# A change to a kernel

A Trainium2 kernel in raw Bass. Each change is traced through the code before it is run; then its result is given, and at the end why.

## The inputs

From the reference program:

~~~python
D_MODEL = 1024
BATCH = 1
SEQ = 256
DEPTH = 1
HEAD_DIM = 64
FOX_HEADS = 8
NSA_HEADS = 8
NSA_KV_HEADS = 2
CMP_BLOCK = 32
CMP_STRIDE = 16
CMP_HIDDEN = 256
SLC_BLOCK = 64
SLC_TOPK = 16
WINDOW = 512
Q_BLOCK = 128
N_GROUPS = 4
EXPERTS_PER_GROUP = 4
N_EXPERTS = N_GROUPS * EXPERTS_PER_GROUP
TOP_K_IN_GROUP = 2
D_EXPERT = 512
RMS_EPS = 1e-6
NEG_INF = -1e30
FORCE_SCORE = 1e4
FOX_W = FOX_HEADS * HEAD_DIM
NSA_W = NSA_HEADS * HEAD_DIM
NSA_KV_W = NSA_KV_HEADS * HEAD_DIM
IN_COLS = (FOX_W, FOX_W, FOX_W, FOX_HEADS,
           NSA_W, NSA_KV_W, NSA_KV_W, NSA_KV_W, NSA_KV_W, NSA_KV_W, NSA_KV_W, 3 * NSA_HEADS,
           D_MODEL, D_MODEL)
D_IN = sum(IN_COLS)
DEPTH_2 = 2
EXPAND = 2
MIX_WIDTH = EXPAND * D_MODEL
HG_WIDTH = MIX_WIDTH // 2
HG_HEAD_DIM = 128
HG_HEADS = HG_WIDTH // HG_HEAD_DIM
HG_CHUNK = 64
ATT_WIDTH = MIX_WIDTH - HG_WIDTH
ATT_HEAD_DIM = 64
ATT_HEADS = ATT_WIDTH // ATT_HEAD_DIM
ATT_KV_HEADS = max(1, ATT_HEADS // 8)
WINDOW_2 = 128
def setup_inputs(seed=0):
    out = dict(first_inputs(seed))
    for name, value in second_inputs(seed + 1).items():
        if name != "x":
            out[name + "_2"] = value
    return out
def setup_inputs(seed=0):
    import zlib
    import numpy as np
    out = dict(_drawn_inputs(seed))
    spreads = {}
    factors = {'norm_mix_g': 3.344,
     'fox_q_g': 8.0,
     'fox_k_g': 8.0,
     'nsa_q_g': 8.0,
     'nsa_k_g': 8.0,
     'cmp_k_pos': 3.819,
     'b_group': 22.898,
     'b_router': 30.946,
     'lb_param_2': 50.584,
     'sinks_2': 21.055,
     'cmp_v_pos': 5.132,
     'norm_ffn_g': 3.996,
     'g_pre_2': 4.814,
     'g_post_2': 7.105,
     'g_head_2': 7.11}
    for name, (base, spread) in spreads.items():
        noise = np.random.default_rng([zlib.crc32(name.encode()), seed]).standard_normal(out[name].shape)
        drawn = base * np.exp(spread * noise) if base else spread * noise
        out[name] = jnp.asarray(drawn.astype(out[name].dtype))
    for name, factor in factors.items():
        out[name] = (out[name] * factor).astype(out[name].dtype)
    return out
~~~

## The kernel

This version passes the check below. Parts that the changes do not touch are left out, as marked.

~~~python
from contextlib import ExitStack
import numpy as np
import concourse.bass as bass
from concourse import mybir
# ... lines 5 to 10 stand in the diff
S = 256
TT = S // P
D = 1024
KT = D // P
HD = 64
PAIRS = 4
EPS = 1e-6
NEG = -1e30
# ... lines 19 to 23 left out
SWA_PAIRS = 8
LB_FLOOR = 1e-20
# ... lines 26 to 31 stand in the diff
N_PANELS = PN_L2 + LAYERS * L2_PANELS
Z5 = 288
PRM = {}
# ... lines 35 to 39 left out
    _n += _w
PRM_W = _n
# ... lines 42 to 51 stand in the diff
    def __init__(self, sem, scope, off, back=0):
        self.sem, self.scope, self.off, self.back = sem, scope, off, back
    def prev(self):
        return Token(self.sem, self.scope, self.off, 1)
class Later:
    def __init__(self):
        self.token = None
# ... lines 59 to 63 left out
class Program:
# ... lines 65 to 73 left out
    def op(self, eng, fn, waits=()):
        token = self.count(eng, 1)
        self.scope.items.setdefault(eng, []).append((fn, list(waits), eng, 1))
        return token
    def dma(self, eng, fn, sem, waits=()):
        if sem not in self.sems:
            self.sems[sem] = self.ctx.enter_context(self.nc.semaphore("dma_" + sem))
        token = self.count(sem, 16)
# ... lines 82 to 157 left out
    def emit_if(self, eng, item, known):
# ... lines 159 to 161 left out
        own = [sem for sem, by in item.count.items() if by and (sem == eng or (eng == "sp" and sem.startswith("slot")))]
# ... lines 163 to 172 left out
        return any(self.uses(x, eng) if isinstance(x, Scope) else True for x in scope.items.get(eng, []))
def build(nc, panels, x_in, prm_in, lay_in, post_in, c0_in, c1_in, c2_in, out):
    ctx = ExitStack()
    with ctx:
        def sb(name, cols, dt=F32, parts=P):
            return ctx.enter_context(nc.sbuf_tensor(name, [parts, cols], dt))
        p = Program(nc, ctx)
# ... lines 180 to 186 stand in the diff
        zin = sb("zin", TT * ZB)
# ... lines 188 to 201 stand in the diff
        free = {b: [] for b in range(8)}
        def bank_waits(*bs):
            return [t for b in bs for t in free[b]]
        def tt(out_, a, b, op, waits=(), eng="dve"):
            f = V if eng == "dve" else G
            return p.op(eng, lambda *i: f.tensor_tensor(out_, a, b, op), waits)
        def ts(out_, a, s1, s2, op0, op1, waits=(), eng="dve"):
# ... lines 209 to 212 left out
        def stt(out_, a, s1, b, op0, op1, waits=()):
            return p.op("dve", lambda *i: V.scalar_tensor_tensor(out_, a, s1, b, op0, op1), waits)
        def red(out_, a, op, waits=()):
            return p.op("dve", lambda *i: V.tensor_reduce(out_, a, AX, op), waits)
        def copy(out_, a, waits=(), eng="dve"):
            if eng == "act":
                return p.op("act", lambda *i: A.activation(out_, a, ACT.Copy), waits)
            f = V if eng == "dve" else G
            return p.op(eng, lambda *i: f.tensor_copy(out_, a), waits)
        def act(out_, a, func, waits=(), **kw):
            return p.op("act", lambda *i: A.activation(out_, a, func, **kw), waits)
        def memz(ap, waits=(), eng="pool"):
            f = V if eng == "dve" else G
            return p.op(eng, lambda *i: f.memset(ap, 0.0), waits)
        def mms(triples, waits=()):
            def run(*i):
                for o, l, r, s0, s1 in triples:
                    last = T.matmul(o, l, r, start=s0, stop=s1)
                return last
            return p.op("pe", run, waits)
        def transposes(pairs, waits=()):
# ... lines 234 to 238 left out
        def bc(ap, n):
            return ap.unsqueeze(len(ap.shape)).to_broadcast(list(ap.shape) + [n])
# ... lines 241 to 244 left out
        slot_free = [[] for _ in range(RING)]
        pos = [0]
        def load_panel(index):
            s = pos[0] % RING
            pos[0] += 1
            dst = slot_ap[s]
            t = p.dma("sp", lambda *i: nc.sync.dma_start(
                dst, panels[index(*i)] if callable(index) else panels[index]), f"slot{s}", slot_free[s])
            return dst, t, s
        def k512(ap):
            return ap.rearrange("p (k n) -> p k n", k=8)
        def k1024(ap):
            return ap.rearrange("p (k n) -> p k n", k=4)
        def fm(ap, k):
# ... lines 259 to 265 stand in the diff
            for g in list(between):
                if next(g, "end") == "end":
                    between.remove(g)
# ... lines 269 to 293 stand in the diff
            t = ts(out_, ss, 1.0 / n, EPS, ALU.mult, ALU.add, waits)
            e = minus_half[0:out_.shape[0], :]
# ... lines 296 to 299 left out
        def norm_transpose(src_tokens, gain, dst_waits):
            ss, rs = stat[:, 0:2], stat[:, 2:4]
            t1 = [act(scr[:, a * D:(a + 1) * D], x3[:, a, :], ACT.Square, [*src_tokens, *dst_waits],
                      accum_out=ss[:, a:a + 1]) for a in range(TT)]
            t2 = rstd(rs, ss, D, t1)
            t3 = [ts(scr[:, a * D:(a + 1) * D], x3[:, a, :], rs[:, a:a + 1], None, ALU.mult, None, [t2, t1[a]])
                  for a in range(TT)]
            outs = []
            for b in range(4):
                q = 4 + b
# ... lines 310 to 319 stand in the diff
        t_prm = p.dma("act", lambda *i: A.dma_start(prm[:, :], prm_in), "prm")
        t_c1 = p.dma("act", lambda *i: A.dma_start(cst[:, 0:C1_W], c1_in), "cst")
# ... lines 322 to 326 left out
        def c1(name):
            return cst[:, C1[name][0]:C1[name][1]]
# ... lines 329 to 351 stand in the diff
            ss = stat[:, 32:32 + n].rearrange("p (a h) -> p a h", a=TT)
            t = tt(sq, view, view, ALU.mult, waits)
            t = red(ss, sq, ALU.add, [t])
            t = rstd(ss, ss, HD, [t])
# ... lines 356 to 363 stand in the diff
                t1 = transposes([(ps[:, b + i, f * S + a * P:f * S + (a + 1) * P],
                                  z3[:, a, col + (2 * i + f) * P:col + (2 * i + f + 1) * P], P)
                                 for f in range(2) for a in range(TT)], [*waits, *bank_waits(b + i)])
                t2 = ts(buf[:, i * 512:(i + 1) * 512], ps[:, b + i, :], gain, HD ** -0.5, ALU.mult, ALU.mult, [t1])
# ... lines 368 to 370 left out
        def k_side(dst, col, npair, gain, b, t):
            outs = []
            per = min(npair, 2)
            for i in range((npair + 1) // 2):
                t1 = transposes([(ps[:, b + i, f * S + a * P:f * S + (a + 1) * P],
                                  z3[:, a, col + (2 * i + f) * P:col + (2 * i + f + 1) * P], P)
                                 for f in range(per) for a in range(TT)], [t, *bank_waits(b + i)])
                for e in range(2):
                    rows = slice(e * HD, (e + 1) * HD)
                    d4 = dst[rows, 2 * i * 512:(2 * i + per) * 512].rearrange("p (f e t) -> p f e t", f=per, e=2)
                    t2 = ts(d4[:, :, e, :], ps[rows, b + i, 0:per * S].rearrange("p (f t) -> p f t", f=per),
# ... lines 382 to 386 left out
        ntri = c1("ntri")
# ... lines 388 to 394 stand in the diff
            k2 = k.rearrange("p (e t) -> p e t", e=2)
# ... lines 396 to 407 left out
            t = mms(m, [*waits, *bank_waits(2, 3)])
            sc = s_buf[:, j * 768:(j + 1) * 768]
            old = s_users[j]
            if forget:
                ts_ = []
                for a, lo, n in ((1, 0, S), (0, 512, P)):
                    for e in range(2):
# ... lines 415 to 420 stand in the diff
            b0 = 192 + 32 * j
# ... lines 422 to 424 left out
            m0 = red(mx[:, 0:2], sc[:, 512:768].rearrange("p (e t) -> p e t", e=2), ALU.max, ts_)
            if sink is not None:
                mx2 = mx.rearrange("p (a e) -> p a e", a=2)
                sk = sink.unsqueeze(1).to_broadcast([P, 2, 2])
                m0 = tt(mx2, mx2, sk, ALU.max, [m0, m1])
                x1 = tt(ex.rearrange("p (a e) -> p a e", a=2), sk, mx2, ALU.subtract, [m0])
            t = ts(ng_, mx, -1.0, None, ALU.mult, None, [m0, m1])
            last = []
# ... lines 433 to 445 left out
        def turn(job):
            j = job["j"]
            sc = s_buf[:, j * 768:(j + 1) * 768]
            t = transposes([(bank(4, 2)[:, i * P:(i + 1) * P], sc[:, i * P:(i + 1) * P], P) for i in range(6)],
                           [*job["probs"], *bank_waits(4, 5)])
# ... lines 451 to 454 left out
        def values(job, v, waits, evac):
# ... lines 456 to 464 left out
            t = mms(m, [job["pt"], *waits, *bank_waits(b)])
            pt_users[j] = [t]
            free[b] = evac(o, job["rec_ap"].rearrange("p (a e) -> p a e", a=2), [t, job["rec"]])
        t_fox = []
        fox = {}
        def fox_evac(pr):
            def evac(o, rec, w):
                e = tt(z3[:, :, ZFQ + pr * P:ZFQ + (pr + 1) * P].rearrange("p a (e d) -> p a e d", e=2), o,
                       bc(rec, HD), ALU.mult, w)
                t_fox.append(e)
                return [e]
            return evac
        jobs = []
        for pr in range(PAIRS):
            jobs.append((
                lambda pr=pr: scores(lambda a: buf_a[:, pr * S + a * P:pr * S + (a + 1) * P],
                                     fox_k[:, pr * 512:(pr + 1) * 512], fox["sides"], c1("causal"),
                                     forget=(2 * pr,)),
# ... lines 483 to 485 left out
        nsa = {"first": [], "last": []}
        def nsa_dst(r):
            return z3[:, :, ZNQ + r * P:ZNQ + (r + 1) * P].rearrange("p a (e d) -> p a e d", e=2)
# ... lines 489 to 495 stand in the diff
                    nsa["first"].append(e2)
                else:
                    e2 = tt(tmp, o, bc(f, HD), ALU.mult, [e1, *nsa["last"][-1:]])
                    nsa["last"].append(tt(nsa_dst(r), nsa_dst(r), tmp, ALU.add, [e2, *nsa["first"]]))
                return [e2]
            return evac
        for branch, kk, zv in ((1, slc_k, ZVS), (2, win_k, ZVW)):
# ... lines 503 to 509 stand in the diff
        def pipeline(jobs):
# ... lines 511 to 519 left out
        kv2 = buf_c[:, 0:1024].rearrange("p (c g t) -> p c g t", c=2, g=2)
# ... lines 521 to 527 stand in the diff
            cp = []
            for c in range(2):
                zc = (ZKC, ZVC)[c]
                t = transposes([(ps[:, 7, a * P:(a + 1) * P], z3[:, a, zc:zc + P], P) for a in range(TT)],
                               [*done_z[4], *bank_waits(7)])
# ... lines 533 to 551 left out
            for c in range(2):
                w, ready, s = load_panel(PN_CMP + c)
                w1 = w.rearrange("p (m n) -> p m n", m=16)
                t = mms([(ps[0:64, 7, 0:256], blk[c][:, m, :, :].rearrange("p g n -> p (g n)"), w1[:, m, :],
                          m == 0, m == 15) for m in range(16)], [ready, *bt[c], *bank_waits(7)])
# ... lines 557 to 582 left out
            t1 = transposes([(ps[0:64, 7, 0:64], kcn, 64)], [t1, *bank_waits(7)])
# ... lines 584 to 587 left out
            t = mms([(ps[:, 7, (a * 4 + r) * 64:(a * 4 + r + 1) * 64], buf_b[:, r * S + a * P:r * S + (a + 1) * P],
                      kc_bd, True, True) for a in range(TT) for r in range(PAIRS)], [*t_kc, *bank_waits(7)])
# ... lines 590 to 605 left out
            for a in range(TT):
                t = transposes([(ps[0:64, 7, r * P:(r + 1) * P], sc[:, (a * 4 + r) * 64:(a * 4 + r + 1) * 64], P)
                                for r in range(PAIRS)], [t_pc, *bank_waits(7)])
# ... lines 609 to 611 left out
                yield
# ... lines 613 to 624 stand in the diff
            tq = head_norm(heads(ZFQ, 8), 8, done_z[0])
# ... lines 626 to 636 left out
            t1 = ts(lx, lx, 0.0, None, ALU.min, None, [t])
# ... lines 638 to 642 left out
            t = mms([(ps[:, 6, 0:8], ntri[:, 0:P], lf2[:, 0:8], True, True),
                     (ps[:, 6, 8:16], ntri[:, P:2 * P], lf2[:, 0:8], True, False),
                     (ps[:, 6, 8:16], ntri[:, 0:P], lf2[:, 8:16], False, True)], [t_lf, *bank_waits(6)])
# ... lines 646 to 652 left out
        def nsa_sides():
# ... lines 654 to 657 left out
            ts_ = head_norm(heads(ZKS, 2), 2, done_z[4])
# ... lines 659 to 663 left out
        def block1_between():
            yield from fox_sides()
# ... lines 666 to 678 stand in the diff
        for n in range(4):
            def to_gate(b, src, t, n=n):
# ... lines 681 to 731 stand in the diff
            e = tt(xs, xs, ps[:, 4 + b, :], ALU.add, [t])
            free[4 + b] = [e]
# ... lines 734 to 741 stand in the diff
            return stat[:, at[0] - n:at[0]]
# ... lines 743 to 745 left out
        free[0] = [t]
# ... lines 747 to 754 left out
        first = c1("first").unsqueeze(1).to_broadcast([P, TT, 4])
# ... lines 756 to 797 left out
        t1 = ts(over, ps[:, 1, 8:12], -1.0, -float(P), ALU.mult, ALU.add, [t])
        free[1] = [t1]
        t1 = ts(over, over, 0.0, None, ALU.max, None, [t1])
        most = small(1)
        t1 = red(most, over, ALU.max, [t1])
# ... lines 803 to 817 left out
        def moe(chunk, waits):
# ... lines 819 to 914 left out
            for a in range(TT):
                for h in range(2):
                    b = 2 * a + h
                    t = mms([(ps[:, b, :], selT[:, g * S + a * P:g * S + (a + 1) * P],
                              rows_out[:, g * D + h * 512:g * D + (h + 1) * 512], g == 0, g == 3)
                             for g in range(4)], [e4, e5, *t_selT, *bank_waits(b)])
# ... lines 921 to 925 left out
        t_x2 = moe(0, t_x1)
        keep = pos[0]
        p.begin_if(flag[0:1, 0:1], [t_flag])
        t_x2 = moe(1, t_x2)
# ... lines 930 to 947 left out
        t_l3 = tt(kf_l, e_l, fl_l, ALU.subtract, [t_l2])
# ... lines 949 to 958 stand in the diff
        for s in range(RING):
            slot_free[s] = [*slots_pre[s], carry_slot[s]]
        x_old = [*t_x2, *carry_x]
# ... lines 962 to 988 stand in the diff
            u1, u2 = (x.rearrange("p (a h d) -> p a h d", a=TT, h=n) for x in (t1, t2))
# ... lines 990 to 1003 left out
        swa = {"out": []}
        def swa_evac(r):
            def evac(o, rec, w):
                e = tt(zb3[:, :, ZQA + r * P:ZQA + (r + 1) * P].rearrange("p a (e d) -> p a e d", e=2), o,
                       bc(rec, HD), ALU.mult, w)
                swa["out"].append(e)
                return [e]
# ... lines 1011 to 1035 left out
        Q, K, FG = gates[:, 0:2048], gates[:, 2048:4096], buf_d[:, :]
# ... lines 1037 to 1039 left out
        for j in range(2):
# ... lines 1041 to 1045 left out
            def f_evac(b, src, t, j=j):
# ... lines 1047 to 1050 left out
                for i in range(2):
                    r = slice(c + i * S, c + (i + 1) * S)
                    t_f.setdefault(j, []).append(ts(FG[:, r], FG[:, r], one_m[:, h + i:h + i + 1],
                                                    floor_[:, h + i:h + i + 1], ALU.mult, ALU.add, [e1]))
# ... lines 1055 to 1062 stand in the diff
            return Q[:, j * 1024:(j + 1) * 1024]
        def k_of(j):
# ... lines 1065 to 1067 left out
        def level(j, lv):
            r, q, k, f = rec_[j], q_of(j), k_of(j), FG[:, j * 1024:(j + 1) * 1024]
            b = 2 + 2 * j
            t = mms([(ps[:, b + n // 4, (n % 4) * P:(n % 4 + 1) * P], k[:, n * P:(n + 1) * P],
                      q[:, n * P:(n + 1) * P], True, True) for n in range(8)],
                    [*r["q"], *r["k"], *bank_waits(b, b + 1)])
# ... lines 1074 to 1092 left out
        def cross(j):
            b = 2 + j
            t = mms([(ps[:, b, h * P:(h + 1) * P], k_of(j)[:, h * S:h * S + P], q_of(j)[:, h * S + P:(h + 1) * S],
                      True, True) for h in range(4)], [*rec_[j]["q"], *rec_[j]["k"], *bank_waits(b)])
# ... lines 1097 to 1099 left out
        def hgrn_values(j):
            m0, m1 = [], []
# ... lines 1102 to 1109 left out
            t = mms(m0 + m1, [rec_[j]["cross"], *rec_[j]["am"], *t_i, *bank_waits(b, b + 1)])
            for a in range(TT):
                e = act(zb3[:, a, ZI + j * 512:ZI + (j + 1) * 512], ps[:, b + a, :], ACT.Copy, [t])
# ... lines 1113 to 1128 stand in the diff
                for j in range(2):
                    level(j, lv)
# ... lines 1131 to 1144 left out
            t = red(ss, sq, ALU.add, [t])
            t = rstd(ss, ss, P, [t])
# ... lines 1147 to 1180 stand in the diff
              for b in range(4)]
        t2 = red(sst, ssb.rearrange("p (a h) -> p a h", a=TT), ALU.add, t1)
        t2 = rstd(rst, sst, D, [t2])
        t_x3 = []
        for b in range(4):
            a, h = b // 2, b % 2
            tmp = scr[:, b * 512:(b + 1) * 512]
            xs = x_tok[:, b * 512:(b + 1) * 512]
            e = stt(tmp, ps[:, 4 + b, :], rst[:, a:a + 1], post[:, h * 512:(h + 1) * 512], ALU.mult, ALU.mult,
                    [t2, t1[b], t_post])
# ... lines 1191 to 1196 stand in the diff
        t = p.dma("sp", lambda *i: nc.sync.dma_start(out.rearrange("o (a p) d -> p (o a) d", p=P), x3), "out", t_x3)
        p.fence("sp", [t])
        block = ctx.enter_context(nc.Block())
        @block.sync
        def _(_e):
            p.emit("sp")
        @block.tensor
        def _(_e):
            p.emit("pe")
        @block.vector
        def _(_e):
            p.emit("dve")
        @block.scalar
        def _(_e):
            p.emit("act")
# ... lines 1212 to 1217 stand in the diff
    ident = np.eye(P, dtype=f)
    ntri = -(s <= np.arange(S)[None, :]).astype(f)
    def by_query(fn):
        k2, k1 = np.arange(S)[None, :], np.arange(P)[None, :]
# ... lines 1222 to 1230 stand in the diff
        dist = (s + a * P) - (n * 16 + 31)
        ok = (dist >= 0) & (n < N_CMP)
        for r in range(PAIRS):
            for g in range(2):
# ... lines 1235 to 1241 stand in the diff
    t = np.arange(P)[None, :]
# ... lines 1243 to 1250 left out
def lay_out(x):
# ... lines 1252 to 1254 left out
    fq, fk, fv, ff, nq, kc, vc, ks, vs, kw, vw, ng, ga, gb = np.split(w, cuts, axis=1)
    nq = nq.reshape(D, 2, 4, HD).transpose(0, 2, 1, 3).reshape(D, 512)
    ng = ng.reshape(D, 2, 4, 3).transpose(0, 3, 2, 1).reshape(D, 24)
    mixed = np.concatenate([kw, vw, ff, ng, np.zeros((D, 512 - Z5), w.dtype)], 1)
    def cols(m):
        n = m.shape[1] // 512
        return list(m.reshape(KT, P, n, 512).transpose(2, 1, 0, 3).reshape(n, P, PANEL))
# ... lines 1262 to 1273 stand in the diff
    for l in range(LAYERS):
        w2 = g["w_in_2"][l]
# ... lines 1276 to 1282 stand in the diff
        pan += rows(wo[1024:].reshape(2, 8, HD, D).transpose(1, 0, 2, 3).reshape(1024, D))
# ... lines 1284 to 1321 left out
~~~

## The check

Each version is built for the chip and then run in the instruction-level simulator with its race detector on. The run must end, and the outputs must be finite and agree with the reference within bounds. A version can fail by a data race, a semaphore race, a deadlock, NaN or inf, wrong values, a read of memory that it has not written, or a refusal by the build. The simulator fills memory that was never written with NaN and refuses most reads of bytes that still belong to an earlier tile.

## Change 1, to the kernel above

~~~diff
--- before.py
+++ after.py
@@ -5,6 +5,7 @@
 from concourse.alu_op_type import AluOpType as ALU
 ACT = mybir.ActivationFunctionType
 F32 = mybir.dt.float32
+F32R = mybir.dt.float32r
 U32 = mybir.dt.uint32
 AX = mybir.AxisListType.X
 P = 128
@@ -26,6 +27,8 @@
 LEVELS = 8
 RING = 3
 PANEL = 4096
+PIECE = 512
+PIECES = 5
 PN_Z, PN_GATE, PN_CMP, PN_FOX_UP, PN_NSA_UP, PN_OUT, PN_MOE = 0, 6, 10, 12, 13, 14, 16
 PN_L2 = PN_MOE + 3 * N_EXP
 L2_PANELS = 17
@@ -42,10 +45,10 @@
 PL = {"g_pre": (0, 8), "g_head": (8, 136), "sinks": (136, 152)}
 PL_IN = 152
 PL_W = PL_IN + 3 * 8
-ZB = 4352
-C1 = {"ntri": (0, 256), "causal": (256, 1024), "alibi": (1024, 4096), "cmp": (4096, 4608), "any": (4608, 4610),
-      "first": (4610, 4614), "slot": (4614, 4742)}
-C1_W = 4742
+ZB = 3328
+C1 = {"ntri": (0, 256), "causal": (256, 1024), "dist": (1024, 1792), "cmp": (1792, 2304), "any": (2304, 2306),
+      "first": (2306, 2310), "slot": (2310, 2438)}
+C1_W = 2438
 C2 = {"band": (0, 768), "cos": (768, 832), "sin": (832, 896), "level": (896, 896 + LEVELS * P)}
 C2_W = 896 + LEVELS * P
 class Token:
@@ -180,7 +183,10 @@
         V, A, T, G = nc.vector, nc.scalar, nc.tensor, nc.gpsimd
         ring = sb("ring", RING * PANEL)
         x_tok = sb("x_tok", TT * D)
-        hT = sb("hT", KT * S)
+        op_hi = sb("op_hi", KT * S, F32R)
+        op_lo = sb("op_lo", KT * S, F32R)
+        w_hi = sb("w_hi", PIECES * PIECE, F32R)
+        w_lo = sb("w_lo", PIECES * PIECE, F32R)
         ident = sb("ident", P)
         prm = sb("prm", PRM_W)
         cst = sb("cst", max(C1_W, C2_W))
@@ -188,14 +194,13 @@
         gates = sb("gates", 16 * S)
         buf_a = sb("buf_a", 1024)
         buf_b = sb("buf_b", 1024)
-        keys = sb("keys", 3072)
+        keys = sb("keys", 2560)
         buf_c = sb("buf_c", 2048)
         buf_d = sb("buf_d", 2048)
         s_buf = sb("s_buf", 2 * 768)
         pt_buf = sb("pt_buf", 2 * 768)
         scr = sb("scr", 2048)
         stat = sb("stat", 1024)
-        s_extra = sb("s_extra", 1024)
         ps = ctx.enter_context(nc.psum_tensor("ps", [P, 8, 512], F32))
         def bank(b, n=1):
             return ps[:, b, :] if n == 1 else ps[:, b:b + n, :].rearrange("p a b -> p (a b)")
@@ -259,7 +264,7 @@
             return ap.rearrange("p (k t) -> p k t", k=k)
         def tm(ap):
             return ap.rearrange("p (a n) -> p a n", a=TT)
-        hT3 = fm(hT[:, :], KT)
+        hi3, lo3 = fm(op_hi[:, :], KT), fm(op_lo[:, :], KT)
         x3 = tm(x_tok[:, :])
         between = []
         def fill():
@@ -269,25 +274,72 @@
         def fill_all():
             while between:
                 fill()
-        def proj_token(panel, n, waits, evac):
-            w, ready, s = panel
+        def split(hi, lo, src, waits):
+            t1 = act(hi, src, ACT.Copy, waits)
+            return [t1, tt(lo, src, hi.bitcast(F32), ALU.subtract, [t1, *waits])]
+        def three(o, l, r, start, stop):
+            return [(o, l[0], r[0], start, False), (o, l[0], r[1], False, False), (o, l[1], r[0], False, stop)]
+        def operand(lo_col, n):
+            return op_hi[:, lo_col:lo_col + n], op_lo[:, lo_col:lo_col + n]
+        plan = []
+        current = []
+        parts = []
+        piece_free = [[] for _ in range(PIECES)]
+        n_piece = [0]
+        def ahead(n):
+            while len(parts) < n and (current or plan):
+                if not current:
+                    index, cols = plan.pop(0)
+                    w, ready, s = load_panel(index)
+                    if cols == PIECE:
+                        views = [w[:, i * PIECE:(i + 1) * PIECE] for i in range(PANEL // PIECE)]
+                    else:
+                        views = [k512(w)[:, k, 0:cols] for k in range(KT)]
+                    current.extend((v, ready, s, cols) for v in views)
+                v, ready, s, cols = current.pop(0)
+                b = n_piece[0] % PIECES
+                n_piece[0] += 1
+                hi, lo = (x[:, b * PIECE:b * PIECE + cols] for x in (w_hi, w_lo))
+                done = split(hi, lo, v, [ready, *piece_free[b]])
+                slot_free[s] = done[1:]
+                parts.append((hi, lo, done, b))
+        def take():
+            ahead(PIECES)
+            two = [parts.pop(0), parts.pop(0)]
+            def used(t):
+                for x in two:
+                    piece_free[x[3]] = [t]
+            return [(x[0], x[1]) for x in two], [t for x in two for t in x[2]], used
+        def proj_token(n, waits, evac):
             toks = []
-            for a in range(TT):
-                t = mms([(ps[:, a, 0:n], hT3[:, k, a * P:(a + 1) * P], k512(w)[:, k, 0:n], k == 0, k == KT - 1)
-                         for k in range(KT)], [ready, *waits, *bank_waits(a)])
-                free[a] = evac(a, ps[:, a, 0:n], t)
-                toks.append(t)
-                slot_free[s] = [t]
-                fill()
+            for i in range(KT // 2):
+                w, ready, used = take()
+                for a in range(TT):
+                    m = []
+                    for j in range(2):
+                        k = 2 * i + j
+                        x = (hi3[:, k, a * P:(a + 1) * P], lo3[:, k, a * P:(a + 1) * P])
+                        m += three(ps[:, a, 0:n], x, w[j], k == 0, k == KT - 1)
+                    t = mms(m, [*ready, *waits, *(bank_waits(a) if i == 0 else [])])
+                    if i == KT // 2 - 1:
+                        free[a] = evac(a, ps[:, a, 0:n], t)
+                        toks.append(t)
+                used(t)
+                if i % 2:
+                    fill()
             return toks
-        def proj_feature(panel, waits, evac):
-            w, ready, s = panel
+        def proj_feature(waits, evac):
             for b in range(2):
-                t = mms([(ps[:, b, f * S:(f + 1) * S], k512(w)[:, k, (2 * b + f) * P:(2 * b + f + 1) * P],
-                          hT3[:, k, :], k == 0, k == KT - 1) for f in range(2) for k in range(KT)],
-                        [ready, *waits, *bank_waits(b)])
+                for f in range(2):
+                    w, ready, used = take()
+                    m = []
+                    for k in range(KT):
+                        c = slice(k % 4 * P, (k % 4 + 1) * P)
+                        w_k = tuple(x[:, c] for x in w[k // 4])
+                        m += three(ps[:, b, f * S:(f + 1) * S], w_k, (hi3[:, k, :], lo3[:, k, :]), k == 0, k == KT - 1)
+                    t = mms(m, [*ready, *waits, *(bank_waits(b) if f == 0 else [])])
+                    used(t)
                 free[b] = evac(b, ps[:, b, :], t)
-                slot_free[s] = [t]
                 fill()
             return t
         def rstd(out_, ss, n, waits):
@@ -310,10 +362,13 @@
                 t = transposes([(ps[:, q, f * S + a * P:f * S + (a + 1) * P],
                                  scr[:, a * D + (2 * b + f) * P:a * D + (2 * b + f + 1) * P], P)
                                 for f in range(2) for a in range(TT)], [*t3, *bank_waits(q)])
-                t = tt(hT3[:, 2 * b:2 * b + 2, :], ps[:, q, :].rearrange("p (f t) -> p f t", f=2),
-                       bc(gain[:, 2 * b:2 * b + 2], S), ALU.mult, [t, *dst_waits])
-                free[q] = [t]
-                outs.append(t)
+                his = [act(hi3[:, 2 * b + f, :], ps[:, q, f * S:(f + 1) * S], ACT.Copy, [t, *dst_waits],
+                           scale=gain[:, 2 * b + f:2 * b + f + 1]) for f in range(2)]
+                los = [stt(lo3[:, 2 * b + f, :], ps[:, q, f * S:(f + 1) * S], gain[:, 2 * b + f:2 * b + f + 1],
+                           hi3[:, 2 * b + f, :].bitcast(F32), ALU.mult, ALU.subtract, [*his, *dst_waits])
+                       for f in range(2)]
+                free[q] = los
+                outs += his + los
             return outs
         t_x = p.dma("act", lambda *i: A.dma_start(x3, x_in.rearrange("o (a p) d -> p (o a) d", p=P)), "x")
         t_id = p.dma("act", lambda *i: A.dma_start(ident[:, :], c0_in), "ident")
@@ -329,23 +384,25 @@
         def c2(name):
             return cst[:, C2[name][0]:C2[name][1]]
         fox_k = keys[:, 0:2048]
-        slc_k = keys[:, 2048:2560]
-        win_k = keys[:, 2560:3072]
-        t_zk = memz(keys[:, :])
+        win_k = keys[:, 2048:2560]
+        slc_k = zin[:, TT * 2848:TT * 2848 + 512]
+        memz(keys[:, :])
+        t_zk = memz(slc_k)
         p.fence("pe", [t_id])
         p.fence("dve", [t_prm])
+        plan += [(i, PIECE if i != 2 else Z5) for i in range(PN_CMP)]
         t_h = norm_transpose([t_x], prmc("g_mix"), [])
         z3 = zin[:, 0:TT * 2848].rearrange("p (a n) -> p a n", a=TT)
         ZFQ, ZFK, ZFV, ZNQ, ZKC, ZVC, ZKS, ZVS, ZKW, ZVW, ZFF, ZNG = (
             0, 512, 1024, 1536, 2048, 2176, 2304, 2432, 2560, 2688, 2816, 2824)
         done_z = {}
-        def z_panel(n, at_):
+        def z_panel(n):
             cols = 512 if n < 5 else Z5
             def to_z(a, src, t, n=n, cols=cols):
                 e = copy(z3[:, a, n * 512:n * 512 + cols], src, [t], "act" if a == 0 else "dve")
                 done_z.setdefault(n, []).append(e)
                 return [e]
-            proj_token(load_panel(at_), cols, t_h, to_z)
+            proj_token(cols, t_h, to_z)
         def head_norm(view, heads, waits):
             n = TT * heads
             sq = scr[:, 0:n * HD].rearrange("p (a h d) -> p a h d", a=TT, h=heads)
@@ -356,8 +413,6 @@
             return tt(view, view, bc(ss, HD), ALU.mult, [t])
         def heads(col, n):
             return z3[:, :, col:col + n * HD].rearrange("p a (h d) -> p a h d", h=n)
-        def transpose_pair(dst, src, b, waits):
-            pass
         def q_side(col, buf, gain, b, waits):
             outs = []
             for i in range(2):
@@ -388,7 +443,7 @@
         cq = stat[:, 112:128].rearrange("p (a h) -> p a h", a=TT)
         o_tok = {}
         job_no = [0]
-        def scores(q, k, waits, bias, forget=None, sink=None):
+        def scores(q, k, waits, bias, forget=None, sink=None, slopes=None):
             j = job_no[0] % 2
             job_no[0] += 1
             job = {"j": j}
@@ -415,6 +470,9 @@
                         r = slice(lo + e * n, lo + (e + 1) * n)
                         ts_.append(stt(sc[:, r], bank(2, 2)[:, r], cq[:, a, forget[0] + e:forget[0] + e + 1],
                                        bias[:, r], ALU.add, ALU.add, [t, fox["cum"], *old]))
+            elif slopes:
+                ts_ = [stt(sc[:, lo:lo + n], bias[:, lo:lo + n], slopes[e], bank(2, 2)[:, lo:lo + n], ALU.mult,
+                           ALU.add, [t, *old]) for e, lo, n in ((0, 0, S), (1, S, S), (0, 512, P), (1, 640, P))]
             else:
                 ts_ = [tt(sc, bank(2, 2)[:, 0:768], bias, ALU.add, [t, *old])]
             free[2] = free[3] = [ts_[-1]]
@@ -489,7 +547,7 @@
         def nsa_evac(r, branch):
             def evac(o, rec, w):
                 f = stat[:, 256 + 8 * branch:260 + 8 * branch].rearrange("p (a e) -> p a e", a=2)
-                tmp = s_extra[:, 0:256].rearrange("p (a e d) -> p a e d", a=2, e=2)
+                tmp = buf_c[:, 1216:1472].rearrange("p (a e d) -> p a e d", a=2, e=2)
                 e1 = tt(f, rec, nsa["gates"][:, :, branch, 2 * r:2 * r + 2], ALU.mult, [*w, nsa["t_gates"]])
                 if branch == 1:
                     e2 = tt(nsa_dst(r), o, bc(f, HD), ALU.mult, [e1])
@@ -503,7 +561,7 @@
             for r in range(PAIRS):
                 jobs.append((
                     lambda r=r, kk=kk: scores(lambda a: buf_b[:, r * S + a * P:r * S + (a + 1) * P], kk,
-                                                     nsa["sides"], c1("alibi")[:, r * 768:(r + 1) * 768]),
+                                             nsa["sides"], c1("dist"), slopes=[slope(e, r) for e in range(2)]),
                     lambda job, r=r, zv=zv, branch=branch: values(
                         job, lambda kt, e: z3[:, kt, zv + e * HD:zv + (e + 1) * HD],
                         [*done_z[4], *done_z[5]], nsa_evac(r, branch))))
@@ -521,7 +579,7 @@
         blk = [buf_d[:, c * 1024:(c + 1) * 1024].rearrange("p (m g n) -> p m g n", m=16, g=2) for c in range(2)]
         kc_bd = buf_c[:, 1024:1088]
         vc_bd = buf_c[0:64, 1088:1216]
-        tmp_n = s_extra[:, :]
+        tmp_n = buf_c[:, 1472:1984]
         def compression():
             t_blk0 = memz(buf_d[:, :], t_fox)
             t_z = memz(buf_c[:, 1024:1216])
@@ -613,12 +671,12 @@
             for a in range(TT):
                 t = mms([(ps[:, 7, r * P:(r + 1) * P], pct[:, (a * 4 + r) * P:(a * 4 + r + 1) * P], vc_bd, True, True)
                          for r in range(PAIRS)], [*t_p, *t_vc, *bank_waits(7)])
-                e = tt(tmp_n[:, 512:1024].rearrange("p (h d) -> p h d", h=8),
+                e = tt(tmp_n.rearrange("p (h d) -> p h d", h=8),
                        ps[:, 7, :].rearrange("p (h d) -> p h d", h=8), bc(fc3[:, a, :], HD), ALU.mult,
                        [t, t_fc, *nsa["last"][-1:]])
                 free[7] = [e]
                 dst = z3[:, a, ZNQ:ZNQ + 512]
-                e = tt(dst, dst, tmp_n[:, 512:1024], ALU.add, [e, *nsa["first"]])
+                e = tt(dst, dst, tmp_n, ALU.add, [e, *nsa["first"]])
                 nsa["last"].append(e)
                 yield
         def fox_sides():
@@ -666,13 +724,13 @@
             yield from pipeline(jobs[:PAIRS])
             between.append(compression())
             yield from pipeline(jobs[PAIRS:])
-        z_panel(0, 0)
-        z_panel(1, 1)
-        z_panel(5, 2)
+        z_panel(0)
+        z_panel(1)
+        z_panel(5)
         between.append(block1_between())
-        z_panel(2, 3)
-        z_panel(3, 4)
-        z_panel(4, 5)
+        z_panel(2)
+        z_panel(3)
+        z_panel(4)
         between.append(nsa_sides())
         g3 = fm(gates[:, :], 16)
         t_gate = {}
@@ -681,51 +739,64 @@
                 e = act(gates[:, (4 * n + 2 * b) * S:(4 * n + 2 * b + 2) * S], src, ACT.Sigmoid, [t])
                 t_gate.setdefault(n // 2, []).append(e)
                 return [e]
-            proj_feature(load_panel(PN_GATE + n), [], to_gate)
-        def turn_512(dst, col, waits, b):
+            proj_feature([], to_gate)
+        def turn_512(at_, col, waits, b):
             outs = []
             for i in range(2):
                 t1 = transposes([(ps[:, b + i, f * S + a * P:f * S + (a + 1) * P],
                                   z3[:, a, col + (2 * i + f) * P:col + (2 * i + f + 1) * P], P)
                                  for f in range(2) for a in range(TT)], [*waits, *bank_waits(b + i)])
-                t2 = copy(dst[:, i * 512:(i + 1) * 512], ps[:, b + i, :], [t1], "act" if i else "dve")
-                free[b + i] = [t2]
-                outs.append(t2)
+                t2 = split(*operand(at_ + i * 512, 512), ps[:, b + i, :], [t1])
+                free[b + i] = t2
+                outs += t2
             return outs
-        def up(panel, src, waits, which):
-            w, ready, s = panel
-            outs = []
+        def up(at_, waits, which):
+            outs, mixed, products = [], [], []
             for i in range(4):
                 b = i % 2
-                t = mms([(ps[:, b, f * S:(f + 1) * S], k1024(w)[:, k, (2 * i + f) * P:(2 * i + f + 1) * P],
-                          src[:, k * S:(k + 1) * S], k == 0, k == 3) for f in range(2) for k in range(4)],
-                        [ready, *waits, *bank_waits(b)])
-                m0 = hT[:, 2 * i * S:(2 * i + 2) * S]
-                g0 = gates[:, (8 * which + 2 * i) * S:(8 * which + 2 * i + 2) * S]
-                tmp = s_extra[:, (i % 2) * 512:(i % 2) * 512 + 512] if which else m0
-                e = tt(tmp, ps[:, b, :], g0, ALU.mult, [t, *t_gate[which], *outs[-2:-1]])
+                w, ready, used = take()
+                m = []
+                for f in range(2):
+                    for k in range(4):
+                        m += three(ps[:, b, f * S:(f + 1) * S], tuple(x[:, k * P:(k + 1) * P] for x in w[f]),
+                                   operand(at_ + k * S, S), k == 0, k == 3)
+                t = mms(m, [*ready, *waits, *bank_waits(b)])
+                used(t)
+                products.append(t)
+                g = [gates[:, (8 * n + 2 * i) * S:(8 * n + 2 * i + 2) * S] for n in range(2)]
+                e = tt(g[which], ps[:, b, :], g[which], ALU.mult, [t, *t_gate[which]])
                 free[b] = [e]
                 if which:
-                    e = tt(m0, m0, tmp, ALU.add, [e])
+                    e = tt(g[0], g[0], g[1], ALU.add, [e, t_up0[i]])
+                    mixed.append((g[0], e))
                 outs.append(e)
-                slot_free[s] = [t]
+                if which and i < 2:
+                    outs += split(*operand(i * 512, 512), g[0], [e])
                 fill()
+            if which:
+                for i in (2, 3):
+                    outs += split(*operand(i * 512, 512), mixed[i][0], [mixed[i][1], products[-1]])
             return outs
         while len(t_fox) < PAIRS:
             fill()
-        up(load_panel(PN_FOX_UP), buf_a, turn_512(buf_a, ZFQ, t_fox, 0), 0)
+        plan += [(PN_FOX_UP, PIECE), (PN_NSA_UP, PIECE), (PN_OUT, PIECE), (PN_OUT + 1, PIECE)]
+        t_up0 = up(0, turn_512(0, ZFQ, t_fox, 0), 0)
         fill_all()
-        t_mix = up(load_panel(PN_NSA_UP), buf_b, turn_512(buf_b, ZNQ, nsa["last"], 0), 1)
-        def down(panels_, lhs, waits, b0, nk):
-            for n, load in enumerate(panels_):
-                w, ready, s = load()
-                t = mms([(ps[:, b0 + 2 * a + h, :], lhs(4 * n + k, a), k1024(w)[:, k, h * 512:(h + 1) * 512],
-                          n == 0 and k == 0, n == len(panels_) - 1 and k == 3)
-                         for k in range(4) for a in range(TT) for h in range(2)],
-                        [ready, *waits, *(bank_waits(*range(b0, b0 + 4)) if n == 0 else [])])
-                slot_free[s] = [t]
+        t_mix = up(1024, turn_512(1024, ZNQ, nsa["last"], 0), 1)
+        def out_product(waits, first, last):
+            for k in range(KT):
+                w, ready, used = take()
+                m = []
+                for h in range(2):
+                    for a in range(TT):
+                        x = (hi3[:, k, a * P:(a + 1) * P], lo3[:, k, a * P:(a + 1) * P])
+                        m += three(ps[:, 4 + 2 * a + h, :], x, w[h], first and k == 0, last and k == KT - 1)
+                t = mms(m, [*ready, *waits, *(bank_waits(4, 5, 6, 7) if first and k == 0 else [])])
+                used(t)
+                if k % 2:
+                    fill()
             return t
-        t = down([lambda: load_panel(PN_OUT), lambda: load_panel(PN_OUT + 1)], lambda k, a: hT3[:, k, a * P:(a + 1) * P], t_mix, 4, 8)
+        t = out_product(t_mix, True, True)
         t_x1 = []
         for b in range(4):
             xs = x_tok[:, b * 512:(b + 1) * 512]
@@ -734,8 +805,9 @@
             t_x1.append(e)
         t_h = norm_transpose(t_x1, prmc("g_ffn"), [])
         wr = prmc("w_route").rearrange("p (k n) -> p k n", k=KT)
-        t = mms([(ps[:, 0, a * 20:(a + 1) * 20], hT3[:, k, a * P:(a + 1) * P], wr[:, k, :], k == 0, k == KT - 1)
-                 for a in range(TT) for k in range(KT)], [*t_h, *bank_waits(0)])
+        t = mms([(ps[:, 0, a * 20:(a + 1) * 20], x[:, k, a * P:(a + 1) * P].bitcast(F32), wr[:, k, :],
+                  k == 0 and x is hi3, k == KT - 1 and x is lo3)
+                 for a in range(TT) for x in (hi3, lo3) for k in range(KT)], [*t_h, *bank_waits(0)])
         at = [384]
         def small(n):
             at[0] += n
@@ -949,10 +1021,12 @@
         cur = stat[:, 800:800 + PL_W]
         post = keys[:, 1024:2048]
         zb3 = zin[:, :].rearrange("p (a n) -> p a n", a=TT)
-        ZI, ZZ, ZQA, ZKA, ZVA, ZZA = 0, 1024, 2048, 3072, 3200, 3328
+        ZI, ZZ, ZQA, ZKA, ZVA = 0, 1024, 2048, 3072, 3200
+        za3 = tm(scr[:, :])
         level_mask = c2("level").bitcast(U32).rearrange("p (l t) -> p l t", l=LEVELS)
         slots_pre = [list(x) for x in slot_free]
         carry_slot = [Later() for _ in range(RING)]
+        carry_w = Later()
         carry_x = [Later() for _ in range(4)]
         p.begin_loop(LAYERS)
         pos[0] = 0
@@ -962,27 +1036,26 @@
         for b in range(8):
             free[b] = []
         s_users[0], s_users[1], pt_users[0], pt_users[1] = [], [], [], []
+        plan += [(lambda l, n=n: l * L2_PANELS + (PN_L2 + n), PIECE if n != 2 else 256) for n in range(L2_PANELS)]
+        for b in range(PIECES):
+            piece_free[b] = [*t_x2, carry_w]
+        ahead(3)
         t_cur = p.op("dve", lambda l: V.tensor_copy(cur, lay[:, bass.ds(l * PL_W, PL_W)]),
                      [*x_old, t_l1, t_l2, t_l3])
         t_post = p.dma("act", lambda l: A.dma_start(post, post_in[l].partition_broadcast(P)), "post", x_old)
         t_A0 = memz(buf_c[:, :], x_old, "dve")
         t_h = norm_transpose([*x_old, t_cur], cur[:, 0:8], [])
-        nxt_panel = [0]
-        def layer_panel():
-            n = nxt_panel[0]
-            nxt_panel[0] += 1
-            return load_panel(lambda l: l * L2_PANELS + (PN_L2 + n))
-        def token_panel(col, n, func=None):
+        def token_panel(dst3, col, n, func=None):
             got = []
             def evac(a, src, t):
-                dst = zb3[:, a, col:col + n]
+                dst = dst3[:, a, col:col + n]
                 e = act(dst, src, func, [t]) if func is not None else copy(dst, src, [t], "act" if a else "dve")
                 got.append(e)
                 return [e]
-            proj_token(layer_panel(), n, t_h, evac)
+            proj_token(n, t_h, evac)
             return got
-        t_qa = token_panel(ZQA, 512) + token_panel(ZQA + 512, 512)
-        t_kva = token_panel(ZKA, 256)
+        t_qa = token_panel(zb3, ZQA, 512) + token_panel(zb3, ZQA + 512, 512)
+        t_kva = token_panel(zb3, ZKA, 256)
         def rope(col, n, dst, t1, t2, waits):
             half = HD // 2
             v = zb3[:, :, col:col + n * HD].rearrange("p a (h d) -> p a h d", h=n)
@@ -1055,8 +1128,8 @@
                     t_k.setdefault(j, []).append(ts(K[:, r], K[:, r], one_m[:, h + i:h + i + 1],
                                                     kf[:, h + i:h + i + 1], ALU.mult, ALU.add, [e2]))
                 return [e2]
-            proj_feature(layer_panel(), t_h, q_evac)
-            proj_feature(layer_panel(), t_h, f_evac)
+            proj_feature(t_h, q_evac)
+            proj_feature(t_h, f_evac)
         rec_ = [{"q": t_q[j], "k": t_k[j], "tot": FG[:, j * 1024:(j + 1) * 1024], "t_tot": t_f[j], "am": [t_A0]}
                 for j in range(2)]
         def q_of(j):
@@ -1113,16 +1186,15 @@
                 free[b + a] = [e]
                 hg["out"].append(e)
         hg = {"out": []}
-        def turn_half(dst, col, waits):
+        def turn_half(col, waits):
             outs = []
-            for i in range(4):
-                b = i
+            for b in range(4):
                 t = transposes([(ps[:, b, f * S + a * P:f * S + (a + 1) * P],
-                                 zb3[:, a, col + (2 * i + f) * P:col + (2 * i + f + 1) * P], P)
+                                 zb3[:, a, col + (2 * b + f) * P:col + (2 * b + f + 1) * P], P)
                                 for f in range(2) for a in range(TT)], [*waits, *bank_waits(b)])
-                e = copy(dst[:, i * 512:(i + 1) * 512], ps[:, b, :], [t], "act" if i % 2 else "dve")
-                free[b] = [e]
-                outs.append(e)
+                e = split(*operand(b * 512, 512), ps[:, b, :], [t])
+                free[b] = e
+                outs += e
             return outs
         def hgrn():
             for lv in range(LEVELS):
@@ -1147,34 +1219,18 @@
             t = tt(oh, oh, bc(ss, P), ALU.mult, [t])
             t = tt(oh, oh, zh, ALU.mult, [t, t_gz])
             hg["normed"] = t
-            for _ in range(3):
-                yield
-            hg["oT"] = turn_half(Q, ZI, [t])
             yield
-        t_za = token_panel(ZZA, 512, ACT.Silu) + token_panel(ZZA + 512, 512, ACT.Silu)
+        t_za = token_panel(za3, 0, 512, ACT.Silu) + token_panel(za3, 512, 512, ACT.Silu)
         while len(swa["out"]) < SWA_PAIRS:
             fill()
         oa = zb3[:, :, ZQA:ZQA + 1024]
-        t_oa = tt(oa, oa, zb3[:, :, ZZA:ZZA + 1024], ALU.mult, [*swa["out"], *t_za], "pool")
+        t_oa = tt(oa, oa, za3, ALU.mult, [*swa["out"], *t_za], "pool")
         between.append(hgrn())
-        t_i = token_panel(ZI, 512) + token_panel(ZI + 512, 512)
-        t_zh = token_panel(ZZ, 512, ACT.Silu) + token_panel(ZZ + 512, 512, ACT.Silu)
-        t_oaT = turn_half(scr, ZQA, [t_oa])
-        bank_waits_y = bank_waits(4, 5, 6, 7)
-        def out_part(src, waits, first, last):
-            for n in range(2):
-                w, ready, s = layer_panel()
-                for k in range(4):
-                    t = mms([(ps[:, 4 + 2 * a + h, :], src[:, (4 * n + k) * S + a * P:(4 * n + k) * S + (a + 1) * P],
-                              k1024(w)[:, k, h * 512:(h + 1) * 512], first and n == 0 and k == 0,
-                              last and n == 1 and k == 3) for a in range(TT) for h in range(2)],
-                            [ready, *waits, *(bank_waits_y if first else [])])
-                    slot_free[s] = [t]
-                    fill()
-            return t
-        out_part(scr, t_oaT, True, False)
+        t_i = token_panel(zb3, ZI, 512) + token_panel(zb3, ZI + 512, 512)
+        t_zh = token_panel(zb3, ZZ, 512, ACT.Silu) + token_panel(zb3, ZZ + 512, 512, ACT.Silu)
+        out_product(turn_half(ZQA, [t_oa]), True, False)
         fill_all()
-        t = out_part(Q, hg["oT"], False, True)
+        t = carry_w_now = out_product(turn_half(ZI, [hg["normed"]]), False, True)
         ssb = stat[:, 1008:1012]
         sst, rst = stat[:, 1012:1014], stat[:, 1014:1016]
         t1 = [act(scr[:, b * 512:(b + 1) * 512], ps[:, 4 + b, :], ACT.Square, [t], accum_out=ssb[:, b:b + 1])
@@ -1191,6 +1247,7 @@
             t_x3.append(tt(xs, xs, tmp, ALU.add, [e]))
         for s in range(RING):
             carry_slot[s].token = slot_free[s][0].prev()
+        carry_w.token = carry_w_now.prev()
         for b in range(4):
             carry_x[b].token = t_x3[b].prev()
         p.end_loop()
@@ -1212,6 +1269,8 @@
         @block.gpsimd
         def _(_e):
             p.emit("pool")
+def slope(g, r):
+    return 2.0 ** (-(g * PAIRS + r + 1))
 def shape_constants():
     f = np.float32
     s = np.arange(P)[:, None]
@@ -1222,9 +1281,7 @@
         return np.concatenate([fn(s + P, k2, 0), fn(s + P, k2, 1), fn(s, k1, 0), fn(s, k1, 1)], 1)
     causal = by_query(lambda q, k, e: np.where(k <= q, 0.0, NEG))
     band = by_query(lambda q, k, e: np.where((k <= q) & (q - k < 128), 0.0, NEG))
-    slope = lambda g, r: np.float32(2.0 ** (-(g * PAIRS + r + 1)))
-    alibi = np.concatenate([by_query(lambda q, k, e: np.where(k <= q, -slope(e, r) * (q - k), NEG))
-                            for r in range(PAIRS)], 1)
+    dist_ = by_query(lambda q, k, e: np.where(k <= q, k - q, NEG))
     n = np.arange(CMP_PAD)[None, :]
     cmp_, any_ = [], []
     for a in range(TT):
@@ -1235,7 +1292,7 @@
                 cmp_.append(np.where(ok, -slope(g, r) * dist, NEG))
         any_.append(ok.any(1, keepdims=True).astype(f))
     first = np.broadcast_to(np.array([4, 3, 2, 1], f), (P, 4))
-    c1 = np.concatenate([ntri, causal, alibi, *cmp_, *any_, first, np.broadcast_to(np.arange(P), (P, P))], 1).astype(f)
+    c1 = np.concatenate([ntri, causal, dist_, *cmp_, *any_, first, np.broadcast_to(np.arange(P), (P, P))], 1).astype(f)
     half = HD // 2
     freq = np.float32(10000.0) ** (-np.arange(half, dtype=f) / np.float32(half))
     ang = [((s + a * P).astype(f) * freq[None, :]).astype(f) for a in range(TT)]
@@ -1262,12 +1319,17 @@
     def rows(m):
         n = m.shape[0] // 512
         return list(m.reshape(n, 4, P, D).transpose(0, 2, 1, 3).reshape(n, P, PANEL))
+    def tiles(m):
+        n = m.shape[1] // 512
+        return list(m.reshape(KT, P, n, 4, P).transpose(2, 1, 3, 0, 4).reshape(n, P, PANEL))
+    def up_tiles(m):
+        return [m.reshape(4, P, 8, P).transpose(1, 2, 0, 3).reshape(P, PANEL)]
     pan = cols(fq) + cols(fk) + cols(mixed) + cols(fv) + cols(nq) + cols(np.concatenate([kc, vc, ks, vs], 1))
-    pan += cols(ga) + cols(gb)
+    pan += tiles(ga) + tiles(gb)
     for nme in ("cmp_k_w1", "cmp_v_w1"):
         pan.append(g[nme][0].reshape(16, P, 256).transpose(1, 0, 2).reshape(P, PANEL))
-    pan += rows(g["w_fox_up"][0])
-    pan += rows(g["w_nsa_up"][0].reshape(2, 4, HD, D).transpose(1, 0, 2, 3).reshape(512, D))
+    pan += up_tiles(g["w_fox_up"][0])
+    pan += up_tiles(g["w_nsa_up"][0].reshape(2, 4, HD, D).transpose(1, 0, 2, 3).reshape(512, D))
     pan += rows(g["w_out"][0])
     for e in range(N_EXP):
         pan += cols(g["w_gate"][0, e]) + cols(g["w_up"][0, e]) + rows(g["w_down"][0, e])
@@ -1276,7 +1338,7 @@
         qh, fh, ih, zh, qa, ka, va, za = np.split(w2, np.cumsum([1024, 1024, 1024, 1024, 1024, 128, 128]), axis=1)
         pair = lambda m: m.reshape(-1, 2, 8, HD).transpose(0, 2, 1, 3).reshape(-1, 1024)
         qa, za = pair(qa), pair(za)
-        qh, fh = cols(qh), cols(fh)
+        qh, fh = tiles(qh), tiles(fh)
         pan += cols(qa) + cols(np.concatenate([ka, va, np.zeros((D, 256), w2.dtype)], 1))
         pan += [qh[0], fh[0], qh[1], fh[1]] + cols(za) + cols(ih) + cols(zh)
         wo = g["w_out_2"][l]
~~~

### Trace

1. Hunks in diff order.
- `F32R`, `PIECE = 512`, `PIECES = 5` are added.
- `ZB` goes from 4352 to 3328; `alibi` becomes `dist` (768 columns); `C1_W` is 2438.
- `hT` is replaced by `op_hi`, `op_lo` (2048 columns) and `w_hi`, `w_lo` (2560), all F32R; `keys` shrinks to 2560; `s_extra` goes.
- `split`, `three`, `ahead`, `take` are new; `proj_token` and `proj_feature` use banks 0 and 1 with split operands.
- `norm_transpose` writes `hi3` and `lo3` from banks 4 to 7.
- `slc_k` moves into `zin[:, 5696:6208]`; two Pool memsets.
- `scores` gains `slopes`; `tmp` and `tmp_n` move into `buf_c`.
- `turn_512`, `up` and `out_product` are rewritten.
- The router reads `hi3` and `lo3` as F32.
- Layer loop: `za3` in `scr`, `carry_w`, `plan`, `ahead(3)`, `turn_half` into `op_hi`/`op_lo`.
- Host: `slope`, `dist_`, `tiles`, `up_tiles`.

2. Who still reads `hT3`? The diff removes `hT = sb(...)` and `hT3 = fm(hT[:, :], KT)`. Every printed use is replaced: both projections, `norm_transpose`, `up`, `down`, the router. The router takes `t_h = norm_transpose(t_x1, ...)`, and `moe` follows it. The body of `moe` (lines 819 to 914) is left out and has no hunk. Its printed tail uses `selT` and `rows_out`, a gathered form. `proj_token` and `proj_feature` change signature with no hunk inside `moe`, which fits a `moe` that calls neither.

3. Space, in fp32 columns. Added: 2048 + 2560 + 2560 net of `hT`, 7168. Removed: `zin` 2·1024 = 2048; `cst` from 4742 to max(2438, 896 + 1024 = 1920) = 2438, so 2304; `keys` 512; `s_extra` 1024; together 5888. Net growth is 1280 columns, 5120 bytes. New total: ring 12288, x_tok 2048, op 4096, w 5120, ident 128, cst 2438, zin 6656, gates 4096, buf_a/b 2048, keys 2560, buf_c/d 4096, s/pt 3072, scr 2048, stat 1024 = 51718 columns = 206872 bytes. The Trainium skill, "SBUF — State Buffer", gives about 208 KiB usable, leaving about 5,900 bytes or somewhat under 1,500 columns for `prm`, `lay` and small tensors. `w_route` alone is 8·20 = 160 columns and `lay` 2·176 = 352. `PRM_W` is in left-out lines; the margin is thin but the known parts fit.

4. Index bounds. `slc_k` ends at 6208 ≤ 6656. `ZVA` 3200 + 128 = 3328 = `ZB`. `tmp` is 1216:1472 (256), `tmp_n` 1472:1984 (512); both lie past `vc_bd` (ends 1216) and within 2048. `post = keys[:, 1024:2048]` fits 2560. Whether `compression` uses `buf_c` above 1216 for something else is in left-out lines.

5. Memsets. `memz(keys)` loses its token; `t_zk` is now the second of these two Pool memsets, on `slc_k`. Both increment the `pool` count on completion, so `t_zk` is reached only after both increments. A waiter on `t_zk` therefore covers `keys` as well.

6. Piece ring, first trips. `plan` holds panels 0 to 9; panel 2 is the mixed one with `Z5`, matching `z_panel(0), (1), (5), (2), (3), (4)`. Take 1: `ahead(5)` splits pieces 0 to 4 into slots 0 to 4 and pops 0, 1. `used(t)` sets `piece_free[0]`, `[1]` to the last matmul group. Take 2: three parts remain, pieces 5 and 6 go to slots 0 and 1 and wait on that group. Take 4 of panel 0 pulls pieces 9 and 10 from panel 1. The live parts are always at most five consecutive numbers, so no slot is overwritten while held.

7. Ring slot release. `slot_free[s] = done[1:]` is the DVE subtract of the last piece; it waits on that piece's ACT copy, and ScalarE and VectorE queues are strict FIFO per the Trainium skill, "PSUM — Partial Sum Buffer". A new panel loads only when `current` is empty, so `slot_free` is final. Compression's `load_panel(PN_CMP + c)` shares the ring. `current` could hold unsplit views of slot s while others load: two CMP loads take s+1 and s+2, and the next load on s comes from `ahead` after `current` empties. With RING = 3 exactly two foreign loads are tolerated, and there are two. Once `plan` is empty, no view is outstanding.

8. Deadlock through queue order? A split waits on a DMA whose slot waits on a DVE or PE token traced earlier in the program, and on `piece_free`, also traced earlier. All waits point backwards in trace order, so no cycle forms outside the loop carries.

9. PSUM groups. In `proj_token` banks 0 and 1 now stay open across `fill()` at i = 1. The printed work run between uses banks 2 to 7; `q_side` and `k_side` take `b` from left-out calls. The old `fill()` after a = 0 ran with bank 1 unclaimed, so this is a new demand on those calls. In `out_product`, banks 4 to 7 stay open. Block 1 has `between` empty after `fill_all()`. In the loop `hgrn` runs inside it: `level` uses b = 2 + 2j, banks 4 and 5 for j = 1. Before `out_product` come four `token_panel` calls with two fills each, 8 fills, as many as before (one per a). The old `out_part` also opened banks 4 to 7 after those 8 fills, so the eight levels finish at the same point. `bank_waits(4..7)` is read at the first k. Remaining work falls to the four fills of the first `out_product`, with `fill_all()` behind them, still before the second product.

10. PSUM readers. `split` from PSUM orders DVE after ACT by `t1`; in `norm_transpose` `los` waits on both `his`. No two engines share a bank at once.

11. `op_hi` overwrites. `turn_512(0, ...)` writes columns 0:1024 after PE transposes issued behind the last gate projection; matmuls complete in order, and the split waits on those transposes. `up(1024, which=1)` splits i = 0, 1 into 0:1024, last read by the first `up`, earlier on PE than `t`. i = 2, 3 wait on `products[-1]`. The second `turn_half` waits on transposes issued after the first `out_product`. The `norm_transpose` writes follow their own transposes likewise.

12. `za3` in `scr`. The evacuation writes follow matmuls that waited on `t_h`, so the norm's use is over. `head_norm`-like squares in `hgrn` start after `between.append(hgrn())`, but `t_oa` runs on Pool and reads `za3`. If `sq` of lines 1131 to 1144 is in `scr`, it needs ordering; the old code kept `t_oaT` in `scr` through that stage, which points to `sq` living elsewhere. `rope` temporaries and SWA jobs are in left-out lines. The final `Square` into `scr` follows the last product, which descends from `t_oa`.

13. Loop counts. Panels: 2 + 1 + 4 + 2 + 2 + 2 + 4 = 17, 136 pieces, all consumed. Each trip repeats the same slot pattern, and `piece_free` waits on `carry_w`, the previous trip's last matmul.

14. Values. `tiles` gives (f, k, col); two pieces per f hold k 0 to 3 and 4 to 7, matching `w[k // 4]`. `up_tiles` gives one piece per output block 2i+f. `rows` gives piece 2k+h. `dist·slope` leaves masked entries at no more than −1e30/256. The residual `src − hi` keeps the sum near exact.

15. Legality. ACT and DVE write F32R in SBUF from fp32 sources, with one PSUM input at most; matmuls pair F32R with F32R, M = 128. On engine writes of float32r the Trainium skill does not say.

16. No printed line yields a fault. The riskiest new access is the reuse of ring and piece slots across interleaved compression loads and loop trips, closed by `slot_free[s] = done[1:]` and `piece_free[b] = [*t_x2, carry_w]`. Residual risks are the SBUF margin, float32r acceptance and unseen `scr` use. The forecast is a pass.

Verdict before the run: it passes the check (chance of passing: 62 in 100).

### Result

The version passed the check.

## Why change 1 passed

A near version failed with a data race:

~~~text
PsumBankConflict: PSUM bank conflict (core 0): DVE READ(ps) and the earlier Activation READ(ps) both use PSUM bank 4, partitions 0-31, and nothing orders them: the earlier instruction is Activation instruction #10 and engine DVE is only synchronized with Activation instructions through #9.
Prior Instruction I-6919 : ACT Activation out=[dt.float32r@op_hi_set+256:[[2048, 128], [1, 256]]] in=[dt.float32@ps_set+2304:[[4096, 128], [1, 256]], 0, dt.float32@prm_set+1:[[512, 128], [1, 1]], 0] func=ActivationFunctionType.Copy  update:S[done_act]++1
[cut]
~~~

From that version to this one (the hunks that bear on the fault; 5 others are left out):

~~~diff
--- before.py
+++ after.py
@@ -368,9 +363,11 @@
                                  scr[:, a * D + (2 * b + f) * P:a * D + (2 * b + f + 1) * P], P)
                                 for f in range(2) for a in range(TT)], [*t3, *bank_waits(q)])
-                for f in range(2):
-                    k = 2 * b + f
-                    outs += split(hi3[:, k, :], lo3[:, k, :], ps[:, q, f * S:(f + 1) * S], [t, *dst_waits],
-                                  gain[:, k:k + 1])
-                free[q] = outs[-2:]
+                his = [act(hi3[:, 2 * b + f, :], ps[:, q, f * S:(f + 1) * S], ACT.Copy, [t, *dst_waits],
+                           scale=gain[:, 2 * b + f:2 * b + f + 1]) for f in range(2)]
+                los = [stt(lo3[:, 2 * b + f, :], ps[:, q, f * S:(f + 1) * S], gain[:, 2 * b + f:2 * b + f + 1],
+                           hi3[:, 2 * b + f, :].bitcast(F32), ALU.mult, ALU.subtract, [*his, *dst_waits])
+                       for f in range(2)]
+                free[q] = los
+                outs += his + los
             return outs
         t_x = p.dma("act", lambda *i: A.dma_start(x3, x_in.rearrange("o (a p) d -> p (o a) d", p=P)), "x")
~~~

The weakest place is `norm_transpose`, where ScalarE and VectorE both read one PSUM bank `q = 4 + b` in two halves. The rule stands in the Trainium skill, "PSUM — Partial Sum Buffer": two engines on one bank and quadrant collide, reads against reads and disjoint columns included. The message agrees with it.

The near version called `split` once per `f`, so the DVE read for `f = 0` waited, by the message's counts, only on the copy for `f = 0` (the body of that `split` is not printed). The copy for `f = 1` could read bank 4 at the same time. The message fits: the prior instruction reads `ps_set+2304`, which is 4·512 + 256 (bank 4, second half), takes its scale from `prm_set+1` and writes `op_hi_set+256`, so `b = 0`, `f = 1`. DVE was synchronized through #9 while that copy is #10; the DVE read is likely the `stt` for `f = 0`.

This version issues both `his` first and gives every `stt` the waits `[*his, *dst_waits]`, so VectorE touches the bank only after both copies have completed. `free[q] = los` then holds the next writer of the bank. The remaining PSUM uses of `split`, in `turn_512` and `turn_half`, read a whole bank with one copy and one subtract ordered by `t1`. By the skill page the unordered pair would also collide on a chip whenever the two reads overlap in time (not run).

The trace in hindsight. Step 10 decided it: `los` waits on both `his`; step 16 ranked ring slots riskier instead. Step 7's "Once `plan` is empty, no view is outstanding" is false as written: `plan.pop(0)` can empty `plan` while `current` still holds that panel's unsplit views, and it is an empty `current` that matters. Step 9's "the eight levels finish at the same point" is unproved, not false: `between.append(hgrn())` precedes the four `token_panel` calls of `t_i` and `t_zh`, 8 fills before and after the change, but whether one fill is one level lies in left-out lines. Step 3's sums recount correctly: 51718 columns, 206872 bytes. Its `lay` size of 352 assumed `LAYERS = 2`. Steps 2, 4, 9 and 12 rested on left-out lines. The pass settles SBUF fit, float32r acceptance by the build, and `scr` and bank use in the simulator only.

To carry over. When a change makes ScalarE and VectorE both read one PSUM bank in pieces, check that each read on the second engine is ordered against all of the first engine's reads of that bank and quadrant, not only against the piece with the same columns.
